# A change to a kernel

A Trainium2 kernel in Tile. Each change is traced through the code before it is run; then its result is given, and at the end why.

## The inputs

From the reference program:

~~~python
D_MODEL = 1024
BATCH = 1
SEQ = 128
DEPTH = 2
DEC_BATCH = 1
DEC_SEQ = 512
PAST_LEN = 128
GRID_W = 64
N_BRANCH = 4
BRANCH_W = D_MODEL // 2
SSM_GROUP = 16
SSM_GROUPS = BRANCH_W // SSM_GROUP
SSM_STATE = 64
FFT_GROUPS = 4
FFT_GW = BRANCH_W // FFT_GROUPS
MLA_HEADS = 8
NOPE_DIM = 64
ROPE_DIM = 32
V_DIM = BRANCH_W // MLA_HEADS
QK_DIM = NOPE_DIM + ROPE_DIM
Q_RANK = 3 * D_MODEL // 8
KV_RANK = D_MODEL // 4
ROPE_THETA = 10000.0
CONV_W = 3
D_FF = -(-8 * D_MODEL // (3 * 256)) * 256
Q_BLOCK = 128
EPS = 1e-6
OFF_SSM = 0
OFF_FFT = OFF_SSM + BRANCH_W
OFF_CQ = OFF_FFT + BRANCH_W
OFF_CKV = OFF_CQ + Q_RANK
OFF_KPE = OFF_CKV + KV_RANK
OFF_CONV = OFF_KPE + ROPE_DIM
IN_COLS = OFF_CONV + 3 * BRANCH_W
kernel_name = 'hybrid_diffusion_trunk_step'
~~~

The reference program's inputs, by name, type and shape:

~~~text
x_prompt: float32 [1, 128, 1024]
x_sample: float32 [1, 512, 1024]
cache_ckv: float32 [1, 2, 128, 256]
cache_kpe: float32 [1, 2, 128, 32]
state_ssm: float32 [1, 2, 2, 32, 64, 2]
c: float32 [1, 1024]
c_ctx: float32 [1024]
norm_mix_g: float32 [2, 1024]
norm_ffn_g: float32 [2, 1024]
w_ada: float32 [2, 1024, 6144]
b_ada: float32 [2, 6144]
w_in: float32 [2, 1024, 3232]
q_a_norm_g: float32 [2, 384]
kv_a_norm_g: float32 [2, 256]
w_uq: float32 [2, 384, 768]
w_ukv: float32 [2, 256, 1024]
q_norm_g: float32 [2, 96]
k_norm_g: float32 [2, 96]
ssm_lam_re: float32 [2, 2, 32, 64]
ssm_lam_im: float32 [2, 2, 32, 64]
ssm_log_dt: float32 [2, 2, 32]
ssm_b_re: float32 [2, 2, 32, 64, 16]
ssm_b_im: float32 [2, 2, 32, 64, 16]
ssm_c_re: float32 [2, 2, 32, 16, 64]
ssm_c_im: float32 [2, 2, 32, 16, 64]
ssm_d: float32 [2, 512]
w_glu: float32 [2, 512, 512]
conv_w: float32 [2, 3, 512]
w_branch: float32 [2, 4, 512, 1024]
w_gate: float32 [2, 1024, 4096]
b_gate: float32 [2, 4096]
w_out: float32 [2, 1024, 1024]
w_ffn_in: float32 [2, 1024, 5632]
w_ffn_out: float32 [2, 2816, 1024]
~~~

## The kernel

This version passes the check below. Parts that the changes do not touch are left out, as marked.

~~~python
import math
from contextlib import ExitStack
import numpy as np
import concourse.bass as bass
import concourse.tile as tile
from concourse import mybir
F32 = mybir.dt.float32
F32R = mybir.dt.float32r
AF = mybir.ActivationFunctionType
ALU = mybir.AluOpType
AX = mybir.AxisListType
PSUM = bass.MemoryType.PSUM
DRAM = bass.MemoryType.DRAM
L = 2
D = 1024
KD = 8
LAT = 512
CTX = 128
NT = LAT + CTX
HALF = NT // 2
NF = 22
NH = 8
EPS = 1e-6
TWO_PI = 2.0 * math.pi
ROUND = 12582912.0
FFN_ROUNDS = [(0, 8), (8, 16), (16, 22)]
V_GMIX, V_GFFN, V_BADA, V_BGATE, V_QA, V_KVA, V_GQ, V_GK, V_CONV, V_DSK, NV = (
    0, 8, 16, 64, 96, 99, 101, 102, 103, 115, 123)
def _tokens():
    lat = np.array([k * 8 + s for s in range(8) for k in range(64)])
    ctx = np.array([k * 8 + s for s in range(8) for k in range(16)])
    return lat, ctx
def _rope_cols():
    r = np.concatenate([np.arange(0, 32, 2), np.arange(1, 32, 2)])
    rs = np.concatenate([np.arange(1, 32, 2), np.arange(0, 32, 2)])
    return r, rs
def _constants():
    lat, ctx = _tokens()
# ... lines 39 to 41 left out
    inv = 10000.0 ** (-np.arange(8) / 8.0)
    ang = np.concatenate([(pos // 64)[:, None] * inv, (pos % 64)[:, None] * inv], -1)
    cos, sin = np.ones((NT, 16)), np.zeros((NT, 16))
    cos[:LAT], sin[:LAT] = np.cos(ang)[lat], np.sin(ang)[lat]
# ... lines 46 to 72 left out
    c["id16"] = i16
    return {k: np.ascontiguousarray(v, np.float32) for k, v in c.items()}
def _tiles(w):
    kt, n = w.shape[0] // 128, w.shape[1] // 128
    return w.reshape(kt, 128, n, 128).transpose(2, 1, 0, 3)
def _cols(v):
    return v.reshape(-1, 128).T
def pack(I):
    lat, ctx = _tokens()
# ... lines 82 to 88 left out
    wi = I["w_in"]
    conv = [1696 + a * 512 + i * 128 + np.arange(128) for i in range(4) for a in (0, 2, 1)]
    cols = np.concatenate([np.arange(1408, 1664), np.arange(1024, 1408), np.arange(0, 1024)] + conv)
    o["win"] = np.stack([_tiles(wi[l][:, cols]) for l in range(L)])
    pe = np.concatenate([1664 + r, 1664 + rs])
    o["wkpe"] = wi[:, :, pe].reshape(L, KD, 128, 64).transpose(0, 2, 1, 3)
    hq = np.concatenate([h * 96 + np.concatenate([np.arange(64), 64 + r, 64 + rs]) for h in range(NH)])
    o["wuq"] = np.stack([_tiles(I["w_uq"][l][:, hq]).reshape(4, 2, 128, 3, 128).transpose(0, 2, 1, 3, 4)
                         for l in range(L)])
    hk = np.concatenate([h * 128 + np.arange(64) for h in range(NH)])
    kv = I["w_ukv"].reshape(L, 2, 128, 1024)
    o["wuk"] = kv[..., hk].transpose(0, 2, 1, 3)
# ... lines 101 to 130 left out
    o["kpec"] = np.concatenate([I["cache_kpe"][0][..., r], I["cache_kpe"][0][..., rs]], -1)
    dp = lambda a: a.transpose(0, 1, 3, 2).reshape(L, 128, 32)
    ldt = np.broadcast_to(I["ssm_log_dt"][:, :, None, :], (L, 2, 64, 32)).reshape(L, 128, 32)
    o["lam"] = np.stack([dp(I["ssm_lam_re"]), dp(I["ssm_lam_im"]), ldt], 2)
    bt = lambda a: a.transpose(0, 1, 3, 2, 4).reshape(L, 128, 32, 16)
    o["sb"] = np.stack([bt(I["ssm_b_re"]), bt(I["ssm_b_im"])], 2)
    ct = lambda a: a.transpose(0, 1, 4, 2, 3).reshape(L, 128, 32, 16)
    o["sc"] = np.stack([ct(I["ssm_c_re"]), ct(I["ssm_c_im"])], 2)
    o["h0"] = I["state_ssm"][0].transpose(0, 1, 3, 4, 2).reshape(L, 128, 2, 32)
    return {k: np.ascontiguousarray(v, np.float32) for k, v in o.items()}
OUTS = {"yT": (128, KD, NT), "ockv": (L, 128, 2, CTX), "okpe": (L, 32, CTX), "ossm": (L, 128, 32, 2)}
def unpack(R):
# ... lines 143 to 152 left out
    kpe[0][:, ctx] = t
    ssm = R["ossm"].reshape(L, 2, 64, 32, 2).transpose(0, 1, 3, 2, 4)[None]
    return yp, ys, ckv, kpe, np.ascontiguousarray(ssm)
class Program:
    def __init__(self, tc, A, O, taps=None):
        self.tc, self.nc, self.A, self.O, self.taps = tc, tc.nc, A, O, taps or {}
        self.n = 0
    def nm(self, s):
        self.n += 1
        return f"{s}_{self.n}"
    def tap(self, name, ap):
        if name in self.taps:
            self.nc.gpsimd.dma_start(out=self.taps[name], in_=ap)
    def t(self, pool, shape, tag, dt=F32, bufs=None):
        kw = {} if bufs is None else {"bufs": bufs}
        return pool.tile(shape, dt, name=self.nm(tag), tag=tag, **kw)
    def split(self, hi, lo, src):
        self.nc.scalar.copy(out=hi, in_=src)
        self.nc.vector.tensor_sub(out=lo, in0=src, in1=hi.bitcast(F32))
    def weights(self, dram, n):
        nc = self.nc
        with self.tc.high_priority():
            raw = self.t(self.wp, [128, 1024], "wraw", bufs=3)
            nc.sync.dma_start(out=raw[:, :n], in_=dram)
            hi = self.t(self.wp, [128, 1024], "whi", F32R, bufs=3)
            lo = self.t(self.wp, [128, 1024], "wlo", F32R, bufs=3)
            self.split(hi[:, :n], lo[:, :n], raw[:, :n])
        return hi, lo
    def main_ps(self):
        return self.t(self.ps, [128, 2, 512], "main", bufs=2)
    def side_ps(self):
        return self.t(self.ps, [128, 2, 512], "side", bufs=2)
    def gemm(self, ps, w, w0, wstep, m, xs, kts):
        nc = self.nc
        hi, lo = w
        for i, k in enumerate(kts):
            a = w0 + i * wstep
            xh, xl = xs[k]
            for t, (ww, xx) in enumerate(((hi, xh), (hi, xl), (lo, xh))):
                for h in range(2):
                    nc.tensor.matmul(ps[:m, h, :HALF], ww[:, a:a + m], xx[:, h * HALF:(h + 1) * HALF],
                                     start=(i == 0 and t == 0), stop=(i == len(kts) - 1 and t == 2))
    def chunk(self, dram, kt, xs, m=128):
        w = self.weights(dram.rearrange("p k m -> p (k m)"), kt * m)
        ps = self.main_ps()
        self.gemm(ps, w, 0, m, m, xs, range(kt))
        return ps
    def mean_rstd(self, pool, sqs, count, tag):
        nc = self.nc
# ... lines 202 to 218 left out
        nc.vector.reciprocal(out=r, in_=s2.rearrange("p a b -> p (a b)"))
        return r
    def norm(self, pool, x, A, B):
        nc = self.nc
        sqs = []
        for k in range(KD):
            sq = self.t(pool, [128, NT], "nsq", bufs=4)
            nc.scalar.activation(out=sq, in_=x[k], func=AF.Square)
            sqs.append(sq)
        r = self.mean_rstd(pool, sqs, D, "nt")
        xs = []
        for k in range(KD):
            t = self.t(pool, [128, NT], "nt")
            nc.vector.tensor_mul(out=t, in0=x[k], in1=r)
            f = self.t(pool, [128, NT], "nt")
            for s, (a, b) in enumerate(((0, LAT), (LAT, NT))):
                nc.scalar.activation(out=f[:, a:b], in_=t[:, a:b], func=AF.Identity,
                                     scale=A[:, k, s:s + 1], bias=B[:, k, s:s + 1])
            xh = self.t(self.xp, [128, NT], "xh", F32R)
            xl = self.t(self.xp, [128, NT], "xl", F32R)
            self.split(xh, xl, f)
            xs.append((xh, xl))
        return xs
    def setup(self, ctx):
        nc, tc, A = self.nc, self.tc, self.A
        pool = lambda name, **k: ctx.enter_context(tc.tile_pool(name=name, **k))
        self.cp = pool("const", bufs=1)
        self.xp = pool("xn", bufs=KD)
        self.wp = pool("w", bufs=3)
        self.ps = pool("ps", bufs=2, space=PSUM)
        self.dp = pool("dram", bufs=1, space=DRAM)
        cp = self.cp
        def const(name, shape):
            t = cp.tile(shape, F32, name=name)
            nc.scalar.dma_start(out=t, in_=A[name])
            return t
        self.cond = const("cond", [128, KD, 2])
        self.vec = []
        for l in range(L):
            v = cp.tile([128, NV], F32, name=f"vec{l}")
            nc.scalar.dma_start(out=v, in_=A["vec"][l])
            self.vec.append(v)
        self.selt = const("selt", [128, 2])
        self.ident = const("ident", [128, 128])
        self.tq = const("tq", [128, NT])
        self.tk = const("tk", [128, 6, 64])
        self.cs = const("cs", [128, 256])
        self.selq = const("selq", [128, 2, 32])
        self.id16 = const("id16", [128, 16])
        self.ones = cp.tile([128, 32], F32, name="ones")
        nc.vector.memset(self.ones, 1.0)
        self.c32 = cp.tile([128, 128], F32, name="c32")
        nc.vector.memset(self.c32, 1.0 / 32.0)
        self.eps = cp.tile([128, 1], F32, name="eps")
        nc.vector.memset(self.eps, EPS)
        self.halfpi = cp.tile([128, 1], F32, name="halfpi")
        nc.vector.memset(self.halfpi, math.pi / 2)
        self.scond = cp.tile([128, KD, 32], F32, name="scond")
        nc.gpsimd.memset(self.scond, 0.0)
        nc.scalar.activation(out=self.scond[:, :, 0:2], in_=self.cond, func=AF.Silu)
        self.ada = [cp.tile([128, 48, 2], F32, name=f"ada{l}") for l in range(L)]
        self.mod = [cp.tile([128, 2, KD, 2], F32, name=f"mod{l}") for l in range(L)]
        d = lambda name, shape: self.dp.tile(shape, F32, name=name)
        self.d_et = [d(f"d_et{l}", [8, 128, 2, 4, 128]) for l in range(L)]
        self.d_f = [d(f"d_f{l}", [8, 128, 2, 4, 128]) for l in range(L)]
        self.d_k = [d(f"d_k{l}", [32, 16, 240]) for l in range(L)]
        self.d_r = [d(f"d_r{l}", [4, 128, 2, 8, 81]) for l in range(L)]
        self.d_mag = [d(f"d_mag{l}", [128, 32]) for l in range(L)]
        self.d_u = [d(f"d_u{l}", [32, 8, 16, 80]) for l in range(L)]
        self.d_y = [d(f"d_y{l}", [4, 128, 8, 80]) for l in range(L)]
        self.d_br = [[d(f"d_br{l}{k}", [4, 128, NT]) for k in range(3)] for l in range(L)]
        self.d_x = d("d_x", [KD, 128, NT])
    def modulation(self, pool, l, f0, f1):
        nc = self.nc
        pt = self.side_ps()
        for n in range(f0 // 2, f1 // 2):
            pm = self.main_ps()
            for g in range(2):
                with self.tc.high_priority():
                    raw = self.t(self.wp, [128, 1024], "wraw", bufs=3)
                    nc.sync.dma_start(out=raw, in_=self.A["wada"][l, n, g].rearrange("p k m -> p (k m)"))
                for j in range(4):
                    nc.tensor.matmul(pm[32 * j:32 * j + 32, 0, :256], self.scond[:, 4 * g + j, :],
                                     raw[:, 256 * j:256 * j + 256], start=(g == 0), stop=(g == 1),
                                     tile_position=(0, 32 * j))
            s = self.t(pool, [128, 256], "adas", bufs=1)
            nc.scalar.copy(out=s, in_=pm[:, 0, :256])
            for i in range(2):
                f = 2 * n + i - f0
                nc.tensor.matmul(pt[:, 0, 2 * f:2 * f + 2], s[:, 128 * i:128 * i + 128], self.selt,
                                 start=True, stop=True)
        m = f1 - f0
        nc.vector.tensor_add(out=self.ada[l][:, f0:f1, :],
                             in0=pt[:, 0, :2 * m].rearrange("p (f s) -> p f s", s=2),
                             in1=self.vec[l][:, V_BADA + f0:V_BADA + f1].unsqueeze(2).to_broadcast([128, m, 2]))
    def scale_cols(self, l, which):
        nc = self.nc
        sc = self.ada[l][:, 8 + 24 * which:16 + 24 * which, :]
        v0 = (V_GMIX, V_GFFN)[which]
        out = self.mod[l][:, which]
        g = self.vec[l][:, v0:v0 + 8].unsqueeze(2).to_broadcast([128, KD, 2])
        nc.vector.tensor_scalar_add(out=out, in0=sc, scalar1=1.0)
        nc.vector.tensor_mul(out=out, in0=out, in1=g)
        return out
    def latents(self, pool, l, xs):
        nc, A, v = self.nc, self.A, self.vec[l]
        def low_rank(n, c0, gcol):
            raw, sq = [], []
            for i in range(n):
                ps = self.chunk(A["win"][l, c0 + i], KD, xs)
                f = self.t(pool, [128, NT], "at")
                nc.scalar.copy(out=f.rearrange("p (a b) -> p a b", a=2), in_=ps[:, :, :HALF])
                q = self.t(pool, [128, NT], "at")
                nc.scalar.activation(out=q.rearrange("p (a b) -> p a b", a=2), in_=ps[:, :, :HALF], func=AF.Square)
                raw.append(f)
                sq.append(q)
            r = self.mean_rstd(pool, sq, 128 * n, "at")
            return raw, r
        raw, r = low_rank(2, 0, V_KVA)
        self.ckv = []
        for i in range(2):
            f = self.t(pool, [128, 768], "at")
            nc.scalar.dma_start(out=f[:, LAT:640], in_=A["ckvc"][l, :, i, :])
            for a, b, o in ((0, LAT, 0), (LAT, NT, 640)):
                nc.vector.scalar_tensor_tensor(out=f[:, o:o + b - a], in0=raw[i][:, a:b],
                                               scalar=v[:, V_KVA + i:V_KVA + i + 1], in1=r[:, a:b],
                                               op0=ALU.mult, op1=ALU.mult)
            nc.gpsimd.dma_start(out=self.O["ockv"][l, :, i, :], in_=f[:, 640:768])
            hi, lo = self.t(pool, [128, 768], "at", F32R), self.t(pool, [128, 768], "at", F32R)
            self.split(hi, lo, f)
            self.ckv.append((hi, lo))
        w = self.weights(A["wkpe"][l].rearrange("p k m -> p (k m)"), 512)
        ps = self.main_ps()
        self.gemm(ps, w, 0, 64, 64, xs, range(KD))
        kpe = self.t(pool, [128, NT], "at")
        nc.scalar.copy(out=kpe[:64].rearrange("p (a b) -> p a b", a=2), in_=ps[:64, :, :HALF])
        nc.gpsimd.dma_start(out=self.O["okpe"][l], in_=kpe[:32, LAT:NT])
        pt = self.side_ps()
        for i in range(5):
            nc.tensor.transpose(pt[:, 0, 64 * i:64 * i + 64], kpe[:64, 128 * i:128 * i + 128], self.ident[:64, :64])
        kp = self.t(pool, [128, 6, 64], "kp", bufs=1)
        nc.scalar.dma_start(out=kp[:, 4, :], in_=A["kpec"][l])
        nc.scalar.copy(out=kp[:, 0:4, :], in_=pt[:, 0, 0:256].rearrange("p (a b) -> p a b", b=64))
        nc.scalar.copy(out=kp[:, 5, :], in_=pt[:, 0, 256:320])
        sq = self.t(pool, [128, 6, 32], "kpsq", bufs=1)
        nc.scalar.activation(out=sq, in_=kp[:, :, 0:32], func=AF.Square)
        self.sspe = self.t(pool, [128, 6], "sspe", bufs=1)
        nc.vector.tensor_reduce(out=self.sspe, in_=sq, op=ALU.add, axis=AX.X)
        tkg = self.t(pool, [128, 6, 64], "tkg", bufs=1)
        gk = self.t(pool, [128, 64], "gk", bufs=1)
        nc.scalar.dma_start(out=gk, in_=A["gkr"][l].partition_broadcast(128))
        nc.vector.tensor_mul(out=tkg, in0=self.tk, in1=gk.unsqueeze(1).to_broadcast([128, 6, 64]))
        nc.vector.tensor_mul(out=tkg, in0=tkg, in1=kp)
        self.krot = self.t(pool, [128, 6, 32], "krot", bufs=1)
        nc.vector.tensor_add(out=self.krot, in0=tkg[:, :, 0:32], in1=tkg[:, :, 32:64])
        raw, r = low_rank(3, 2, V_QA)
        self.cq = []
        for i in range(3):
            f = self.t(pool, [128, NT], "at")
            nc.vector.scalar_tensor_tensor(out=f, in0=raw[i], scalar=v[:, V_QA + i:V_QA + i + 1], in1=r,
                                           op0=ALU.mult, op1=ALU.mult)
            hi, lo = self.t(pool, [128, NT], "at", F32R), self.t(pool, [128, NT], "at", F32R)
            self.split(hi, lo, f)
            self.cq.append((hi, lo))
    def keys_values(self, pool, l):
        nc, A = self.nc, self.A
        wk = self.weights(A["wuk"][l].rearrange("p k m -> p (k m)"), 1024)
        wv = self.weights(A["wuv"][l].rearrange("p k m -> p (k m)"), 1024)
        self.kn = self.t(pool, [128, 6, 512], "kn", bufs=1)
        self.v = self.t(pool, [128, 6, 512], "v", bufs=1)
        ss = self.t(pool, [128, 6, 8], "ssk", bufs=1)
        for i in range(6):
            ps = self.main_ps()
            for b, (hi, lo) in enumerate((wk, wv)):
                for k in range(2):
                    ch, cl = (c[:, 128 * i:128 * i + 128] for c in self.ckv[k])
                    for t, (c, w) in enumerate(((ch, hi), (ch, lo), (cl, hi))):
                        nc.tensor.matmul(ps[:, b, :], c, w[:, 512 * k:512 * k + 512],
                                         start=(k == 0 and t == 0), stop=(k == 1 and t == 2))
            sq = self.t(pool, [128, NH, 64], "at")
            nc.scalar.activation(out=sq.rearrange("p a b -> p (a b)"), in_=ps[:, 0, :], func=AF.Square)
            nc.vector.tensor_reduce(out=ss[:, i, :], in_=sq, op=ALU.add, axis=AX.X)
            nc.vector.tensor_copy(out=self.kn[:, i, :], in_=ps[:, 0, :])
            nc.scalar.copy(out=self.v[:, i, :], in_=ps[:, 1, :])
        nc.vector.tensor_add(out=ss, in0=ss, in1=self.sspe.unsqueeze(2).to_broadcast([128, 6, 8]))
        nc.scalar.activation(out=ss, in_=ss, func=AF.Sqrt, scale=1.0 / 96.0, bias=self.eps)
        self.rk = self.t(pool, [128, 6, 8], "rk", bufs=1)
        nc.vector.reciprocal(out=self.rk, in_=ss)
    def queries(self, pool, l):
        nc, A, v = self.nc, self.A, self.vec[l]
        self.q = self.t(pool, [128, NH, NT], "q", bufs=1)
        st = self.side_ps()
        for c in range(4):
            w = self.weights(A["wuq"][l, c].rearrange("p a k m -> p (a k m)"), 768)
            for e in range(2):
                h = 2 * c + e
                ps = self.main_ps()
                self.gemm(ps, w, 384 * e, 128, 128, self.cq, range(3))
                sq = self.t(pool, [128, NT], "at")
                nc.scalar.activation(out=sq.rearrange("p (a b) -> p a b", a=2), in_=ps[:, :, :HALF], func=AF.Square)
                nc.vector.scalar_tensor_tensor(out=self.q[:, h, :].rearrange("p (a b) -> p a b", a=2),
                                               in0=ps[:, :, :HALF], scalar=v[:, V_GQ:V_GQ + 1],
                                               in1=self.tq.rearrange("p (a b) -> p a b", a=2),
                                               op0=ALU.mult, op1=ALU.mult)
                j = h % 4
                for b in range(2):
                    nc.tensor.matmul(st[32 * j:32 * j + 32, b, :HALF], self.selq[:, h // 4, :],
                                     sq[:, b * HALF:(b + 1) * HALF], start=(h < 4), stop=(h >= 4),
                                     tile_position=(0, 32 * j))
        s = self.t(pool, [128, NT], "at")
        nc.scalar.activation(out=s.rearrange("p (a b) -> p a b", a=2), in_=st[:, :, :HALF], func=AF.Sqrt,
                             scale=1.0 / 96.0, bias=self.eps)
        r = self.t(pool, [128, NT], "at")
        nc.vector.reciprocal(out=r, in_=s)
        pt = self.side_ps()
        flat = pt.rearrange("p a b -> p (a b)")
        for i in range(5):
            nc.tensor.transpose(flat[:, 128 * i:128 * i + 128], r[:, 128 * i:128 * i + 128], self.ident)
        self.rq = self.t(pool, [128, 5, 128], "rq", bufs=1)
        nc.scalar.activation(out=self.rq.rearrange("p a b -> p (a b)"), in_=flat[:, :640], func=AF.Copy,
                             scale=96.0 ** -0.5)
    def head(self, pool, l, h, y):
        nc, v = self.nc, self.vec[l]
        kx = self.t(pool, [128, 6, 128], "at")
        rk = self.rk[:, :, h]
        nc.vector.tensor_mul(out=kx[:, :, 0:64], in0=self.kn[:, :, 64 * h:64 * h + 64],
                             in1=rk.unsqueeze(2).to_broadcast([128, 6, 64]))
        nc.vector.tensor_mul(out=kx[:, :, 64:128].rearrange("p a (b c) -> p a b c", b=2),
                             in0=self.krot.unsqueeze(2).to_broadcast([128, 6, 2, 32]),
                             in1=rk.unsqueeze(2).unsqueeze(3).to_broadcast([128, 6, 2, 32]))
        pt = self.side_ps()
        for i in range(6):
            nc.tensor.transpose(pt[:, i // 3, 128 * (i % 3):128 * (i % 3) + 128], kx[:, i, :], self.ident)
        kh, kl = self.t(pool, [128, 768], "at", F32R), self.t(pool, [128, 768], "at", F32R)
        gk = v[:, V_GK:V_GK + 1]
        nc.scalar.activation(out=kh.rearrange("p (a b) -> p a b", a=2), in_=pt[:, :, :384], func=AF.Copy, scale=gk)
        nc.vector.scalar_tensor_tensor(out=kl.rearrange("p (a b) -> p a b", a=2), in0=pt[:, :, :384], scalar=gk,
                                       in1=kh.bitcast(F32).rearrange("p (a b) -> p a b", a=2),
                                       op0=ALU.mult, op1=ALU.subtract)
        qh, ql = self.t(pool, [128, NT], "at", F32R), self.t(pool, [128, NT], "at", F32R)
        self.split(qh, ql, self.q[:, h, :])
        e = 64 * (h % 2)
        for i in range(5):
            nk = 640 if i < 4 else 128
            k0 = 0 if i < 4 else 640
            rq = self.rq[:, i, 32 * (h % 4) + h // 4:32 * (h % 4) + h // 4 + 1]
            ps = self.side_ps()
            qs = slice(128 * i, 128 * i + 128)
            step = min(nk, HALF)
            for t, (a, b) in enumerate(((qh, kh), (qh, kl), (ql, kh))):
                for c in range(nk // step):
                    nc.tensor.matmul(ps[:, c, :step], a[:, qs], b[:, k0 + c * step:k0 + (c + 1) * step],
                                     start=(t == 0), stop=(t == 2))
            s = ps[:, :nk // step, :step]
            small = self.t(pool, [128, 4], "sm", bufs=4)
            nc.vector.tensor_reduce(out=small[:, 0:1], in_=s, op=ALU.max, axis=AX.XY, negate=True)
            nc.vector.tensor_mul(out=small[:, 1:2], in0=small[:, 0:1], in1=rq)
            p = self.t(pool, [128, 640], "at")
            nc.scalar.activation(out=p[:, :nk].rearrange("p (a b) -> p a b", b=step), in_=s, func=AF.Exp,
                                 scale=rq, bias=small[:, 1:2], accum_out=small[:, 2:3])
            nc.vector.reciprocal(out=small[:, 3:4], in_=small[:, 2:3])
            nc.vector.tensor_scalar_mul(out=p[:, :nk], in0=p[:, :nk], scalar1=small[:, 3:4])
            pt = self.side_ps()
            flat = pt.rearrange("p a b -> p (a b)")
            n = nk // 128
            for c in range(n):
                nc.tensor.transpose(flat[:, 128 * c:128 * c + 128], p[:, 128 * c:128 * c + 128], self.ident)
            pT = self.t(pool, [128, 640], "at")
            nc.scalar.copy(out=pT[:, :nk], in_=flat[:, :nk])
            out = pt[e:e + 64, 1, 256:384]
            for c in range(n):
                kt = c if i < 4 else 5
                nc.tensor.matmul(out, self.v[:, kt, 64 * h:64 * h + 64], pT[:, 128 * c:128 * c + 128],
                                 start=(c == 0), stop=(c == n - 1), tile_position=(0, e))
            nc.vector.tensor_copy(out=y[e:e + 64, qs], in_=out)
    def fourier(self, pool, l, i, ps, dft, dftc):
        nc = self.nc
        u = self.t(pool, [128, NT], "ct")
        nc.scalar.copy(out=u.rearrange("p (a b) -> p a b", a=2), in_=ps[:, :, :HALF])
        pq = self.t(pool, [128, 5, 256], "pq", bufs=1)
        p1, p2 = self.side_ps(), None
        for t in range(4):
            nc.tensor.matmul(p1[:, t // 2, 256 * (t % 2):256 * (t % 2) + 256], u[:, 128 * t:128 * t + 128], self.cs,
                             start=True, stop=True)
        nc.scalar.copy(out=pq[:, 0:4, :], in_=p1.rearrange("p a (b c) -> p (a b) c", b=2))
        p2 = self.side_ps()
        nc.tensor.matmul(p2[:, 0, :256], u[:, LAT:NT], self.cs, start=True, stop=True)
        nc.scalar.copy(out=pq[:, 4, :], in_=p2[:, 0, :256])
        p3 = self.side_ps()
        for a in range(2):
            for t in range(4):
                nc.tensor.matmul(p3[:, a, :HALF], pq[:, t, 128 * a:128 * a + 128], dft[:, a, t, :],
                                 start=(t == 0), stop=(t == 3))
        for a in range(2):
            nc.tensor.matmul(p3[:, 0, 384:512], pq[:, 4, 128 * a:128 * a + 128], dftc[:, a, :],
                             start=(a == 0), stop=(a == 1))
        b = self.t(pool, [128, HALF], "ct")
        nc.scalar.copy(out=b, in_=p3[:, 1, :HALF])
        y = self.t(pool, [128, NT], "ct")
        nc.vector.tensor_sub(out=y[:, 0:HALF], in0=p3[:, 0, :HALF], in1=b)
        nc.vector.tensor_add(out=y[:, HALF:LAT], in0=p3[:, 0, 255:63:-1], in1=b[:, 255:63:-1])
        nc.vector.tensor_copy(out=y[:, LAT:NT], in_=p3[:, 0, 384:512])
        nc.gpsimd.dma_start(out=self.d_br[l][1][i], in_=y)
    def conv(self, pool, l, i, xs):
        nc = self.nc
        w = [self.vec[l][:, V_CONV + 3 * i + t:V_CONV + 3 * i + t + 1] for t in range(3)]
        two = lambda ap: ap.rearrange("p (a b) -> p a b", a=2)
        ps = self.chunk(self.A["win"][l, 13 + 3 * i], KD, xs)
        h = self.t(pool, [128, NT], "ct")
        nc.scalar.copy(out=two(h), in_=ps[:, :, :HALF])
        ps = self.chunk(self.A["win"][l, 14 + 3 * i], KD, xs)
        t = self.t(pool, [128, NT], "ct")
        nc.vector.tensor_mul(out=two(t), in0=ps[:, :, :HALF], in1=two(h))
        y = self.t(pool, [128, NT], "ct")
        nc.vector.tensor_scalar_mul(out=y, in0=t, scalar1=w[1])
        for o, n in ((0, 64), (LAT, 16)):
            e = o + 8 * n
            for wt, dst, src in ((w[0], (o + n, e), (o, e - n)), (w[0], (o + 1, o + n), (e - n, e - 1)),
                                 (w[2], (o, e - n), (o + n, e)), (w[2], (e - n, e - 1), (o + 1, o + n))):
                nc.vector.scalar_tensor_tensor(out=y[:, dst[0]:dst[1]], in0=t[:, src[0]:src[1]], scalar=wt,
                                               in1=y[:, dst[0]:dst[1]], op0=ALU.mult, op1=ALU.add)
        ps = self.chunk(self.A["win"][l, 15 + 3 * i], KD, xs)
        nc.vector.tensor_mul(out=two(y), in0=ps[:, :, :HALF], in1=two(y))
        nc.gpsimd.dma_start(out=self.d_br[l][2][i], in_=y)
    def ssm_tables(self, pool, l):
        nc, A = self.nc, self.A
        T = lambda shape, tag, **k: self.t(pool, shape, tag, **k)
        sm = lambda tag, n=1: T([128, n, 32] if n > 1 else [128, 32], tag, bufs=1)
        V = nc.vector
        lam = sm("t_lam", 3)
# ... lines 549 to 578 left out
        def cmul(o, a, b, shape, tmp, neg_im=False):
            t1, t2 = tmp
            V.tensor_mul(out=t1, in0=a[0], in1=b[0])
            V.tensor_mul(out=t2, in0=a[1], in1=b[1])
            V.tensor_sub(out=o[0], in0=t1, in1=t2)
            V.tensor_mul(out=t1, in0=a[0], in1=b[1])
            V.tensor_mul(out=t2, in0=a[1], in1=b[0])
            V.tensor_add(out=o[1], in0=t1, in1=t2)
        for w in (1, 2, 4):
            tmp = [T([128, 4, 32], "t_tmp4", bufs=2)[:, :w, :] for _ in range(2)]
            cmul([pw[:, c, w + 1:2 * w + 1, :] for c in range(2)], [pw[:, c, 1:w + 1, :] for c in range(2)],
                 [pw[:, c, w, :].unsqueeze(1).to_broadcast([128, w, 32]) for c in range(2)], None, tmp)
        pc = T([128, 2, 10, 32], "t_pc", bufs=1)
        pb = T([128, 2, 8, 32], "t_pb", bufs=1)
        for c in range(2):
            nc.scalar.copy(out=pc[0:64, c, 0:9, :], in_=pw[0:64, c, :, :])
            V.memset(pc[0:64, c, 9, :], 0.0)
            nc.scalar.copy(out=pc[64:128, c, 1:10, :], in_=pw[64:128, c, 8::-1, :])
            V.memset(pc[64:128, c, 0, :], 0.0)
            nc.scalar.copy(out=pb[0:64, c, :, :], in_=pw[0:64, c, 7::-1, :])
            nc.scalar.copy(out=pb[64:128, c, :, :], in_=pw[64:128, c, 0:8, :])
        den, t1, t2 = sm("t_den"), sm("t_s1"), sm("t_s2")
        V.tensor_mul(out=t1, in0=lre, in1=lre)
# ... lines 602 to 616 left out
        for blk in range(8):
# ... lines 618 to 625 left out
            tmp = [T([128, 4, 10, 16], "t_tmp", bufs=2) for _ in range(2)]
            cmul([bb[:, 0, 0:4, :], bb[:, 1, 0:4, :]], f, [b[:, 0], b[:, 1]], None, [t[:, :, 0, :] for t in tmp])
            G = T([128, 2, 4, 10, 16], "t_G", bufs=1)
            sh = [128, 4, 10, 16]
# ... lines 630 to 641 left out
            for i in range(2):
                nc.gpsimd.dma_start(out=self.d_f[l][blk, :, i].rearrange("p g (j c) -> p g j c", c=16),
                                    in_=G[:, i, :, 1:9, :])
            pk = self.side_ps()
            for i in range(2):
                for j in range(4):
                    for d in range(2):
                        rows = slice(64 * d, 64 * d + 64)
                        nc.tensor.matmul(
                            pk[32 * j:32 * j + 32, d, :128],
                            bb[rows, i, j:j + 2, :].rearrange("p a b -> p (a b)"),
                            G[rows, i, j, 2 * d:2 * d + 8, :].rearrange("p a b -> p (a b)"),
                            start=(i == 0), stop=(i == 1), tile_position=(64 * d, 32 * j))
            kx = T([128, 240], "t_kx", bufs=2)
            nc.scalar.copy(out=kx[:, 0:128], in_=pk[:, 1, 0:128])
            nc.scalar.copy(out=kx[:, 128:240], in_=pk[:, 0, 16:128])
            V.tensor_add(out=kx[:, 112:128], in0=kx[:, 112:128], in1=pk[:, 0, 0:16])
            V.scalar_tensor_tensor(out=kx[:, 112:128], in0=self.id16,
                                   scalar=self.vec[l][:, V_DSK + blk:V_DSK + blk + 1],
# ... lines 661 to 663 left out
            E = T([128, 2, 4, 8, 16], "t_E", bufs=1)
            sh = [128, 4, 8, 16]
            tmp = [T([128, 4, 10, 16], "t_tmp", bufs=2)[:, :, 0:8, :] for _ in range(2)]
            cmul([E[:, 0], E[:, 1]], [bb[:, i, 0:4, :].unsqueeze(2).to_broadcast(sh) for i in range(2)],
                 [pb[:, i, :, g0:g0 + 4].rearrange("p j g -> p g j").unsqueeze(3).to_broadcast(sh) for i in range(2)],
                 None, tmp)
            pe = self.side_ps()
            for i in range(2):
# ... lines 672 to 677 left out
        for blk in range(4):
            R = T([128, 2, 8, 81], "t_G", bufs=1)
# ... lines 680 to 683 left out
            for w in (1, 2, 4, 8, 16, 32):
# ... lines 685 to 687 left out
                cmul([R[:, i, :, w + 1:w + 1 + m] for i in range(2)], [R[:, i, :, 1:1 + m] for i in range(2)],
                     [R[:, i, :, w:w + 1].to_broadcast([128, 8, m]) for i in range(2)], None, tmp)
            nc.scalar.copy(out=R[:, :, :, 64:81], in_=R[:, :, :, 0:17])
            nc.gpsimd.dma_start(out=self.d_r[l][blk], in_=R)
    def ssm_block(self, pool, l, b, ycm):
        nc, V = self.nc, self.nc.vector
        T = lambda shape, tag, bufs: self.t(pool, shape, tag, bufs=bufs)
        S = lambda: self.t(pool, [128, 8, 81], "s_t", bufs=6)
# ... lines 696 to 700 left out
        R = T([128, 2, 8, 81], "s_R", 1)
# ... lines 702 to 706 left out
        F = T([128, 2, 2, 4, 128], "s_F", 1)
        nc.sync.dma_start(out=F.rearrange("p b i g m -> p b (i g m)"),
                          in_=self.d_f[l][2 * b:2 * b + 2].rearrange("b p i g m -> p b (i g m)"))
        M = T([128, 8, 128], "s_M", 1)
# ... lines 711 to 736 left out
        Rr, Ri = R[:, 0], R[:, 1]
        t1, t2, dr, di = S(), S(), S(), None
        V.tensor_mul(out=t1, in0=Rr, in1=sri[0])
        V.tensor_mul(out=t2, in0=Ri, in1=sri[1])
# ... lines 741 to 745 left out
        V.tensor_sub(out=di, in0=t1, in1=t2)
        flat = lambda x: x.rearrange("p g k -> p (g k)")
        w = []
        for x in (dr, di):
# ... lines 750 to 752 left out
        X = []
# ... lines 754 to 777 left out
    def glu(self, pool, l, ycm):
# ... lines 779 to 785 left out
        for c in range(2):
            w = self.weights(self.A["wglu"][l, c].rearrange("p a k m -> p (a k m)"), 1024)
            for e in range(2):
# ... lines 789 to 801 left out
                out.append((hi, lo))
        return out
    def branch(self, pool, l, k, ys, acc, xs, first):
        nc = self.nc
        if ys is None:
            ys = []
            for i in range(4):
# ... lines 809 to 812 left out
                ys.append((hi, lo))
        w = None
        for d in range(KD):
            n = k * KD + d
            pg = self.chunk(self.A["wgate"][l, n], KD, xs)
            s = self.t(pool, [128, NT], "m_s")
            two = lambda ap: ap.rearrange("p (a b) -> p a b", a=2)
            nc.scalar.activation(out=two(s), in_=pg[:, :, :HALF], func=AF.Sigmoid,
                                 bias=self.vec[l][:, V_BGATE + n:V_BGATE + n + 1])
            if d % 2 == 0:
                w = self.weights(self.A["wbr"][l, k, d // 2].rearrange("p a k m -> p (a k m)"), 1024)
            pp = self.main_ps()
            self.gemm(pp, w, 512 * (d % 2), 128, 128, ys, range(4))
            if first:
                nc.vector.tensor_mul(out=two(acc[d]), in0=pp[:, :, :HALF], in1=two(s))
            else:
                nc.vector.tensor_mul(out=two(s), in0=pp[:, :, :HALF], in1=two(s))
                nc.vector.tensor_add(out=acc[d], in0=acc[d], in1=s)
    def residual(self, x, ps, gcol):
        nc = self.nc
        for o, p, n, s in ((0, ps[:, 0, 0:HALF], HALF, 0), (HALF, ps[:, 1, 0:LAT - HALF], LAT - HALF, 0),
                           (LAT, ps[:, 1, LAT - HALF:HALF], CTX, 1)):
            nc.vector.scalar_tensor_tensor(out=x[:, o:o + n], in0=p, scalar=gcol[:, s:s + 1], in1=x[:, o:o + n],
                                           op0=ALU.mult, op1=ALU.add)
    def mixer_in(self, l, xs):
        nc, tc = self.nc, self.tc
        with tc.tile_pool(name=f"p1a{l}", bufs=12, reuse_waits="tile") as pa, \
                tc.tile_pool(name=f"p1b{l}", bufs=6, reuse_waits="tile") as pb:
            two = lambda ap: ap.rearrange("p (a b) -> p a b", a=2)
            self.latents(pa, l, xs)
            for i in range(4):
                ps = self.chunk(self.A["win"][l, 5 + i], KD, xs)
                u = self.t(pb, [128, 8, 80], "ct")
                h0, h1 = ps[:, 0, :HALF], ps[:, 1, :HALF]
                nc.scalar.copy(out=u[:, 0:5, 0:64], in_=h0.rearrange("p (s k) -> p s k", k=64))
                nc.scalar.copy(out=u[:, 5:8, 0:64], in_=h1[:, 0:192].rearrange("p (s k) -> p s k", k=64))
                nc.scalar.copy(out=u[:, :, 64:80], in_=h1[:, 192:320].rearrange("p (s k) -> p s k", k=16))
                for g in range(8):
                    nc.gpsimd.dma_start(out=self.d_u[l][8 * i + g].rearrange("s c k -> c s k"),
                                        in_=u[16 * g:16 * g + 16])
            self.keys_values(pa, l)
            self.queries(pa, l)
            y = None
            for h in range(NH):
                if h % 2 == 0:
                    y = self.t(pa, [128, NT], "ya", bufs=1)
                self.head(pa, l, h, y)
                if h % 2:
                    nc.gpsimd.dma_start(out=self.d_br[l][0][h // 2], in_=y)
            dft = self.t(pb, [128, 2, 4, HALF], "dft", bufs=1)
            nc.scalar.dma_start(out=dft, in_=self.A["dft"])
            dftc = self.t(pb, [128, 2, 128], "dftc", bufs=1)
            nc.scalar.dma_start(out=dftc, in_=self.A["dftc"])
            for i in range(4):
                ps = self.chunk(self.A["win"][l, 9 + i], KD, xs)
                self.fourier(pb, l, i, ps, dft, dftc)
            for i in range(4):
                self.conv(pb, l, i, xs)
    def mixer_out(self, l, xs):
        tc = self.tc
        with tc.tile_pool(name=f"p2{l}", bufs=2, reuse_waits="tile") as p:
            acc = [self.t(p, [128, NT], "acc", bufs=KD) for _ in range(KD)]
            ycm = [self.t(p, [128, 8, 80], "ycm", bufs=4) for _ in range(4)]
            self.ybufs = 12
            for b in range(4):
                self.ssm_block(p, l, b, ycm[b])
            orig = self.t
            def t(pool, shape, tag, dt=F32, bufs=None):
                return orig(pool, shape, tag, dt, 12 if tag == "yb" else bufs)
            self.t = t
            self.branch(p, l, 3, None, acc, xs, True)
            self.branch(p, l, 1, None, acc, xs, False)
            self.branch(p, l, 2, None, acc, xs, False)
            ys = self.glu(p, l, ycm)
            self.branch(p, l, 0, ys, acc, xs, False)
            self.t = orig
            out = []
            for d in range(KD):
                self.tap(f"mg{l}_{d}", acc[d])
                xh = self.t(self.xp, [128, NT], "xh", F32R)
                xl = self.t(self.xp, [128, NT], "xl", F32R)
                self.split(xh, xl, acc[d])
                out.append((xh, xl))
        return out
    def tail(self, l, ms):
        nc, tc, A = self.nc, self.tc, self.A
        last = l == L - 1
        with tc.tile_pool(name=f"p3{l}", bufs=3, reuse_waits="tile") as p:
            x = []
            for d in range(KD):
                t = self.t(p, [128, NT], "x", bufs=KD)
                nc.gpsimd.dma_start(out=t, in_=A["xT"][:, d, :] if l == 0 else self.d_x[d])
                x.append(t)
            for d in range(KD):
                ps = self.chunk(A["wout"][l, d], KD, ms)
                self.residual(x[d], ps, self.ada[l][:, 16 + d, :])
                self.tap(f"xm{l}_{d}", x[d])
            xs = self.norm(p, x, self.scale_cols(l, 1), self.ada[l][:, 24:32, :])
            two = lambda ap: ap.rearrange("p (a b) -> p a b", a=2)
            hs = [None] * NF
            def ffn_in(f):
                pg = self.chunk(A["wfi"][l, f], KD, xs)
                s = self.t(p, [128, NT], "f_s", bufs=2)
                nc.scalar.activation(out=two(s), in_=pg[:, :, :HALF], func=AF.Silu)
                pu = self.chunk(A["wfi"][l, NF + f], KD, xs)
                nc.vector.tensor_mul(out=two(s), in0=pu[:, :, :HALF], in1=two(s))
                hi = self.t(p, [128, NT], "hh", F32R, bufs=9)
                lo = self.t(p, [128, NT], "hl", F32R, bufs=9)
                self.split(hi, lo, s)
                hs[f] = (hi, lo)
            nxt = 0
            for r, (f0, f1) in enumerate(FFN_ROUNDS):
                while nxt < min(f1 + 1, NF):
                    ffn_in(nxt)
                    nxt += 1
                for d in range(KD):
                    ps = self.chunk(A["wfo"][l, d][:, f0:f1, :], f1 - f0, hs[f0:f1])
                    self.residual(x[d], ps, self.ada[l][:, 40 + d, :])
                    if r == len(FFN_ROUNDS) - 1:
                        nc.gpsimd.dma_start(out=self.O["yT"][:, d, :] if last else self.d_x[d], in_=x[d])
            if last:
                return None
            with tc.tile_pool(name=f"p3t{l}", bufs=2, reuse_waits="tile") as pt:
                self.modulation(pt, l + 1, 0, 48)
                self.ssm_tables(pt, l + 1)
                return self.norm(p, x, self.scale_cols(l + 1, 0), self.ada[l + 1][:, 0:8, :])
    def emit(self):
        with ExitStack() as ctx:
            self.setup(ctx)
            nc, tc = self.nc, self.tc
            with tc.tile_pool(name="p0t", bufs=2, reuse_waits="tile") as pt, \
                    tc.tile_pool(name="p0", bufs=3, reuse_waits="tile") as p:
                x = []
                for d in range(KD):
                    t = self.t(p, [128, NT], "x", bufs=KD)
                    nc.scalar.dma_start(out=t, in_=self.A["xT"][:, d, :])
                    x.append(t)
                self.modulation(pt, 0, 0, 16)
                xs = self.norm(p, x, self.scale_cols(0, 0), self.ada[0][:, 0:8, :])
                self.ssm_tables(pt, 0)
                self.modulation(pt, 0, 16, 48)
            for l in range(L):
                if l == 0:
                    for k in range(KD):
                        self.tap(f"xh{l}_{k}", xs[k][0].bitcast(F32))
                self.mixer_in(l, xs)
                ms = self.mixer_out(l, xs)
                xs = self.tail(l, ms)
def kernel(**inputs):
    import concourse.bacc as _bacc
    from concourse.bass_utils import run_bass_kernel_spmd as _run
    arrays = pack({k: np.asarray(v) for k, v in inputs.items()})
    nc = _bacc.Bacc("TRN2", target_bir_lowering=False, num_devices=1)
    A = {n: nc.dram_tensor(n, a.shape, mybir.dt.from_np(a.dtype), kind="ExternalInput").ap()
         for n, a in arrays.items()}
    O = {n: nc.dram_tensor(n, s, F32, kind="ExternalOutput").ap() for n, s in OUTS.items()}
    with tile.TileContext(nc) as tc:
        Program(tc, A, O).emit()
    r = _run(nc, [arrays], core_ids=[0])
    return unpack({n: r.results[0][n] for n in OUTS})
~~~

## The check

Each version is built for the chip and then run in the instruction-level simulator with its race detector on. The run must end, and the outputs must be finite and agree with the reference within bounds. A version can fail by a data race, a semaphore race, a deadlock, NaN or inf, wrong values, a read of memory that it has not written, or a refusal by the build. The simulator fills memory that was never written with NaN and refuses most reads of bytes that still belong to an earlier tile. Tile gives a tile its slot at its first write; tiles of one tag take their slots in the order in which the code first writes them, while other ready work may be reordered; a deadlock over slots is found when the kernel is built. The race detector takes semaphore waits and drains, with what follows from them, as order. Queue order serves between TensorE's matmuls and transposes, except in the row-tile case below; on another engine it does not order a compute instruction's write after an earlier compute instruction's read, whatever the distance. It also counts as data races, when nothing orders them, two engines on one PSUM bank and 32-partition quadrant, reads included; two matmuls from different row tiles of one tiling mode into one bank and quadrant; and two Pool instructions in which different Q7 cores both read or both write the same 16 partitions, the cores being counted from each operand's start partition. A wait on an engine's compute instruction covers its earlier compute instructions. Most reads of SBUF or PSUM bytes last written under another tensor's name are refused, padding included.

## Change 1, to the kernel above

~~~diff
--- before.py
+++ after.py
@@ -301,7 +301,7 @@
                     nc.tensor.matmul(pm[32 * j:32 * j + 32, 0, :256], self.scond[:, 4 * g + j, :],
                                      raw[:, 256 * j:256 * j + 256], start=(g == 0), stop=(g == 1),
                                      tile_position=(0, 32 * j))
-            s = self.t(pool, [128, 256], "adas", bufs=1)
+            s = self.t(self.cp, [128, 256], "adas", bufs=1)
             nc.scalar.copy(out=s, in_=pm[:, 0, :256])
             for i in range(2):
                 f = 2 * n + i - f0
@@ -380,12 +380,12 @@
             hi, lo = self.t(pool, [128, NT], "at", F32R), self.t(pool, [128, NT], "at", F32R)
             self.split(hi, lo, f)
             self.cq.append((hi, lo))
-    def keys_values(self, pool, l):
+    def keys_values(self, pk, pool, l):
         nc, A = self.nc, self.A
         wk = self.weights(A["wuk"][l].rearrange("p k m -> p (k m)"), 1024)
         wv = self.weights(A["wuv"][l].rearrange("p k m -> p (k m)"), 1024)
-        self.kn = self.t(pool, [128, 6, 512], "kn", bufs=1)
-        self.v = self.t(pool, [128, 6, 512], "v", bufs=1)
+        self.kn = self.t(pk, [128, 6, 512], "kn", bufs=1)
+        self.v = self.t(pk, [128, 6, 512], "v", bufs=1)
         ss = self.t(pool, [128, 6, 8], "ssk", bufs=1)
         for i in range(6):
             ps = self.main_ps()
@@ -402,11 +402,11 @@
             nc.scalar.copy(out=self.v[:, i, :], in_=ps[:, 1, :])
         nc.vector.tensor_add(out=ss, in0=ss, in1=self.sspe.unsqueeze(2).to_broadcast([128, 6, 8]))
         nc.scalar.activation(out=ss, in_=ss, func=AF.Sqrt, scale=1.0 / 96.0, bias=self.eps)
-        self.rk = self.t(pool, [128, 6, 8], "rk", bufs=1)
+        self.rk = self.t(pk, [128, 6, 8], "rk", bufs=1)
         nc.vector.reciprocal(out=self.rk, in_=ss)
-    def queries(self, pool, l):
+    def queries(self, pk, pool, l):
         nc, A, v = self.nc, self.A, self.vec[l]
-        self.q = self.t(pool, [128, NH, NT], "q", bufs=1)
+        self.q = self.t(pk, [128, NH, NT], "q", bufs=1)
         st = self.side_ps()
         for c in range(4):
             w = self.weights(A["wuq"][l, c].rearrange("p a k m -> p (a k m)"), 768)
@@ -434,7 +434,7 @@
         flat = pt.rearrange("p a b -> p (a b)")
         for i in range(5):
             nc.tensor.transpose(flat[:, 128 * i:128 * i + 128], r[:, 128 * i:128 * i + 128], self.ident)
-        self.rq = self.t(pool, [128, 5, 128], "rq", bufs=1)
+        self.rq = self.t(pk, [128, 5, 128], "rq", bufs=1)
         nc.scalar.activation(out=self.rq.rearrange("p a b -> p (a b)"), in_=flat[:, :640], func=AF.Copy,
                              scale=96.0 ** -0.5)
     def head(self, pool, l, h, y):
@@ -836,9 +836,9 @@
                                            op0=ALU.mult, op1=ALU.add)
     def mixer_in(self, l, xs):
         nc, tc = self.nc, self.tc
-        with tc.tile_pool(name=f"p1a{l}", bufs=12, reuse_waits="tile") as pa, \
+        with tc.tile_pool(name=f"p1k{l}", bufs=1, reuse_waits="tile") as pk, \
+                tc.tile_pool(name=f"p1a{l}", bufs=12, reuse_waits="tile") as pa, \
                 tc.tile_pool(name=f"p1b{l}", bufs=6, reuse_waits="tile") as pb:
-            two = lambda ap: ap.rearrange("p (a b) -> p a b", a=2)
             self.latents(pa, l, xs)
             for i in range(4):
                 ps = self.chunk(self.A["win"][l, 5 + i], KD, xs)
@@ -850,15 +850,19 @@
                 for g in range(8):
                     nc.gpsimd.dma_start(out=self.d_u[l][8 * i + g].rearrange("s c k -> c s k"),
                                         in_=u[16 * g:16 * g + 16])
-            self.keys_values(pa, l)
-            self.queries(pa, l)
+            self.keys_values(pk, pa, l)
+            self.queries(pk, pa, l)
             y = None
             for h in range(NH):
                 if h % 2 == 0:
-                    y = self.t(pa, [128, NT], "ya", bufs=1)
+                    y = self.t(pa, [128, NT], "at")
                 self.head(pa, l, h, y)
                 if h % 2:
                     nc.gpsimd.dma_start(out=self.d_br[l][0][h // 2], in_=y)
+            for i in range(4):
+                self.conv(pb, l, i, xs)
+                if l == 0:
+                    self.modulation(None, 0, 16 + 8 * i, 24 + 8 * i)
             dft = self.t(pb, [128, 2, 4, HALF], "dft", bufs=1)
             nc.scalar.dma_start(out=dft, in_=self.A["dft"])
             dftc = self.t(pb, [128, 2, 128], "dftc", bufs=1)
@@ -866,8 +870,6 @@
             for i in range(4):
                 ps = self.chunk(self.A["win"][l, 9 + i], KD, xs)
                 self.fourier(pb, l, i, ps, dft, dftc)
-            for i in range(4):
-                self.conv(pb, l, i, xs)
     def mixer_out(self, l, xs):
         tc = self.tc
         with tc.tile_pool(name=f"p2{l}", bufs=2, reuse_waits="tile") as p:
@@ -908,6 +910,9 @@
                 self.residual(x[d], ps, self.ada[l][:, 16 + d, :])
                 self.tap(f"xm{l}_{d}", x[d])
             xs = self.norm(p, x, self.scale_cols(l, 1), self.ada[l][:, 24:32, :])
+            if not last:
+                with tc.tile_pool(name=f"p3t{l}", bufs=2, reuse_waits="tile") as pt:
+                    self.ssm_tables(pt, l + 1)
             two = lambda ap: ap.rearrange("p (a b) -> p a b", a=2)
             hs = [None] * NF
             def ffn_in(f):
@@ -924,6 +929,8 @@
             for r, (f0, f1) in enumerate(FFN_ROUNDS):
                 while nxt < min(f1 + 1, NF):
                     ffn_in(nxt)
+                    if not last and nxt % 3 == 1:
+                        self.modulation(None, l + 1, 6 * (nxt // 3), 6 * (nxt // 3) + 6)
                     nxt += 1
                 for d in range(KD):
                     ps = self.chunk(A["wfo"][l, d][:, f0:f1, :], f1 - f0, hs[f0:f1])
@@ -932,10 +939,7 @@
                         nc.gpsimd.dma_start(out=self.O["yT"][:, d, :] if last else self.d_x[d], in_=x[d])
             if last:
                 return None
-            with tc.tile_pool(name=f"p3t{l}", bufs=2, reuse_waits="tile") as pt:
-                self.modulation(pt, l + 1, 0, 48)
-                self.ssm_tables(pt, l + 1)
-                return self.norm(p, x, self.scale_cols(l + 1, 0), self.ada[l + 1][:, 0:8, :])
+            return self.norm(p, x, self.scale_cols(l + 1, 0), self.ada[l + 1][:, 0:8, :])
     def emit(self):
         with ExitStack() as ctx:
             self.setup(ctx)
@@ -947,10 +951,10 @@
                     t = self.t(p, [128, NT], "x", bufs=KD)
                     nc.scalar.dma_start(out=t, in_=self.A["xT"][:, d, :])
                     x.append(t)
-                self.modulation(pt, 0, 0, 16)
+                self.modulation(None, 0, 0, 16)
                 xs = self.norm(p, x, self.scale_cols(0, 0), self.ada[0][:, 0:8, :])
-                self.ssm_tables(pt, 0)
-                self.modulation(pt, 0, 16, 48)
+                with tc.high_priority(offset=-6000):
+                    self.ssm_tables(pt, 0)
             for l in range(L):
                 if l == 0:
                     for k in range(KD):
~~~

### Trace

1. The diff, hunk by hunk.
- `modulation`: the `adas` tile [128, 256] f32, bufs=1, moves to `self.cp`.
- `keys_values`: `kn`, `v`, `rk` move to a new pool `pk`.
- `queries`: `q`, `rq` move to `pk`.
- `mixer_in`: opens `p1k{l}` (bufs=1) and drops an unused `two`. `y` moves from tag `ya` (bufs=1) to tag `at` (12 slots). `conv` moves ahead of `fourier`, with `modulation(0, 16+8i, 24+8i)` after each call for l=0.
- `tail`: `ssm_tables(l+1)` in pool `p3t` moves ahead of the FFN. `modulation(l+1, 6j, 6j+6)` follows `ffn_in(nxt)` when `nxt % 3 == 1`. The old `modulation(l+1, 0, 48)` is removed.
- `emit`: `modulation(0, 16, 48)` is removed and `ssm_tables(pt, 0)` gets another priority.

2. Is `y` in `at` starved of slots, as a cycle? A new tile takes a free slot, so `y` removes one of 12 for two heads.
- `at` tiles alive inside `head`: `y`, `kx`, `kh`, `kl`, `qh`, `ql`, `p`, `pT`, which makes 8. `kx` dies after its six transposes.
- Earlier long-lived `at` tiles are `ckv` (4) and `cq` (6). Their last readers are the matmuls of `keys_values` and `queries`, which need nothing from `head`.
- `y` gets its slot at `tensor_copy(out=y[e:e + 64, qs])`, i=0 of an even head, but it is created before `kx`. The tag order is the order of first writes: kx, kh, kl, qh, ql, p, pT, y. Each of these waits only on tiles written before it.
- The previous `y` is released by the `d_br[l][0][h // 2]` DMA, which depends on earlier work only.
Eight tiles fit in 12 slots, so no cycle forms.

3. Is all of `y` written before its DMA? h=0 writes partitions 0:64 and h=1 writes 64:128, columns 0:128 through 512:640. That covers [128, 640]. The slot is 768 wide, but only the 640 columns are read.

4. Space in `mixer_in`. `kn`, `v`, `q`, `rk`, `rq` change pool at equal size. `ya` (2560 B) goes and `adas` (1024 B) joins the constant pool. The net change is a fall of 1536 B.

5. Space in `tail`. `p3t` was already nested inside `p`. Tags of `p`: `x` 8×2560, `nsq` 4×2560, `nt` 3×2560, `f_s` 2×2560, `hh` and `hl` 9×2560 each, 89600 B in all. If the pool is sized over all its tags, the coexistence is as before, with `adas` merely moved from `p3t` to `cp`. The tile list of `ssm_tables` is partly left out, so a total cannot be formed. `mixer_out` grows by 1024 B, and `ssm_block`, `glu` and `branch` are partly left out there too.

6. Layer 0 modulation coverage. `emit` writes `ada[0][:, 0:16]`. The conv loop writes 16:24, 24:32, 32:40 and 40:48. The first reads of 16:48 are in `tail(0)`, namely `ada[l][:, 16 + d]`, `scale_cols(l, 1)` on 32:40, `24:32` and `40 + d`, all after `mixer_in(0)`. For (16, 24): n=8..11, f=0..7, `pt` columns 0:16, m=8. Layer 0 is fully covered.

7. PSUM slots in the interleaved calls. `pt = self.side_ps()` stays alive over the call while `pm` rotates through the 2 `main` slots. `conv` and `ffn_in` have consumed their `main` tiles in code order before `modulation` starts: `pg` by the Silu, `pu` by `tensor_mul`. In the FFN the only other `side` users are the earlier `ssm_tables` tiles, which depend on nothing later. `wraw` tiles are released by `split` or by the four `pm` matmuls. Each `adas` tile is released by its two `pt` matmuls. No wait points forward in code order.

8. Layer 1 modulation coverage. `not last` holds for l=0 only. The while loop runs `nxt < min(f1 + 1, 22)`.
- Round 0: nxt=0..8. Calls at nxt=1, 4, 7 give (0, 6), (6, 12), (12, 18).
- Round 1: nxt=9..16. Calls at 10, 13, 16 give (18, 24), (24, 30), (30, 36).
- Round 2: nxt=17..21. A call at 19 gives (36, 42).
- The call for (42, 48) would need nxt=22, and `min(23, 22)` = 22 ends the loop after nxt=21.
Inside a call such as (6, 12): n=3..5, f=0..5, which is consistent. Seven calls of 6 columns cover 0:42. The removed `self.modulation(pt, l + 1, 0, 48)` was the writer of 42:48, and `mixer_in` calls `modulation` only `if l == 0` and only for layer 0. So `ada[1][:, 42:48, :]` has no writer.

9. Who reads those columns? The closing `norm` of `tail(0)` uses `scale_cols(1, 0)` on 8:16 and `ada[1][:, 0:8]`, both written. In `tail(1)` the reads 16:24, 24:32 and 32:40 are written. Then round 0 runs `self.residual(x[d], ps, self.ada[l][:, 40 + d, :])`. d=0 and d=1 read columns 40 and 41, written by the (36, 42) call. d=2 reads column 42 as `scalar=gcol[:, s:s + 1]` in `scalar_tensor_tensor`, and d=7 reads column 47. These bytes were never written.

10. How does that read show? `ada1` is a tile of `cp`, the first pool opened, alive for the whole kernel, with a tag of its own. No earlier tile held its bytes, so the refusal for another tile's bytes has no owner to name. The bytes are fresh memory. The check lists a read of unwritten memory as a failure of its own, and also says such memory holds NaN. If the read runs, `x[2]` to `x[7]` become NaN in all 640 columns and reach `yT` through the round 2 DMA. If the read is flagged, the run stops at d=2, round 0, l=1. The Trainium skill does not say which. The refusal is stated only for bytes of an earlier tile or another name, while the NaN fill is stated for exactly this case.

11. Remaining places. `ssm_tables(pt, 1)` writes DRAM tiles `d_f[1]`, `d_r[1]` and others, read in `mixer_out(1)`, later in code order. Its printed inputs are `A`, the kernel's own inputs, and `vec[1]` and constants, these last two set up in `setup`. The priority offset in `emit` moves ready work only, and `d_*[0]` is read in `mixer_out(0)` under tracked dependencies. `conv` writes `d_br[l][2]` and `fourier` writes `d_br[l][1]`, so the swap touches disjoint tiles sharing 6 `ct` slots, with at most 3 alive per call.

12. Weighing. Steps 2, 3, 6, 7 and 11 close. Space in steps 4 and 5 shows no printed overflow, though a build refusal cannot be excluded. The fault of steps 8 and 9 is certain on every schedule: six gate columns of layer 1 are read unwritten. Since those bytes never belonged to another tile, the forecast is NaN carried into `yT`, with a flagged unwritten read as the close alternative.

Verdict before the run: it produces NaN or inf (chance of passing: 2 in 100).

### Result

The version read memory that it had not written, or went out of bounds.

~~~text
RuntimeError: Attempt to read data for sbuf tensor ada1_101 (id: 22) accessed memory that's uninitialized
~~~

## Trying a fix

Step 8 found this fault, and step 9 its reader: `ada1_101` (id 22) is `ada[1]`, whose columns 42:48 no call writes. The test must select eight values of `nxt` in 0..21; remainder 0 does, with `nxt // 3` running from 0 to 7.

~~~diff
--- before.py
+++ after.py
@@ -930,5 +930,5 @@
                 while nxt < min(f1 + 1, NF):
                     ffn_in(nxt)
-                    if not last and nxt % 3 == 1:
+                    if not last and nxt % 3 == 0:
                         self.modulation(None, l + 1, 6 * (nxt // 3), 6 * (nxt // 3) + 6)
                     nxt += 1
~~~

Calls now follow `ffn_in` at 0, 3, 6, 9, 12, 15, 18 and 21, covering 0:48 without gap or overlap before the closing `norm`. No tile, tag or pool size changes, and the build already accepted the space. The added call rotates the same `wraw`, `main`, `side` and `adas` slots. What remains is a race or slot cycle in the moved work that the early stop hid, which the traced dependencies make unlikely. Chance of passing: 90 in 100.

The patched version passed the check.

The run confirms that the added coverage removes the uninitialized read, and that the space, slots and order of this build pass the check; the patched version was not run on a chip. The patch cures the fault: eight calls write 0:48. It adds no order beyond what the extra call needs and keeps the interleaving with `ffn_in`, so no part of the change is given up. The other hunks were not tested alone. The early stop could not have hidden a slot cycle, as the try says: a deadlock over slots is found when the kernel is built, and the first version had passed its build.

## Why change 1 failed

A tile filled in pieces is whole only if the pieces cover every column that is read later; this comes from the code's own count. Before the change, `self.modulation(pt, l + 1, 0, 48)` guaranteed that for layer 1.

A chip would be harmed too (not run): by the code, six FFN gate columns would take whatever those SBUF bytes held and scale the updates of `x[2]` to `x[7]`, which go to `yT`.

The trace in hindsight. The cause was right, but the forecast form of failure was not. Steps 8 and 9 decided it, and they hold. Step 12 is false in "the forecast is NaN carried into `yT`": the simulator stopped at the uninitialized read. That choice rested on a guess in step 10, which left both forms open; the message settles it as a flagged read. The space doubt of steps 5 and 12 is settled, since the version built and ran. Steps 5, 7 and 11 rested partly on left-out lines, those of `ssm_tables` among them; the patched version passed with these parts as they were.

To carry over. When one call that fills a whole tile is split into pieces triggered by a loop counter, list the counter values that fire up to the loop's true last value and check that the pieces cover every column read later.
